# A change to a kernel

A Trainium2 kernel in Tile. Each change is traced through the code before it is run; then its result is given, and at the end why.

## The inputs

From the reference program:

~~~python
D_MODEL = 2048
BATCH = 1
SEQ = 256
DEPTH = 1
DIL_PAIRS = ((128, 1), (512, 4), (2048, 16))
N_GROUPS = len(DIL_PAIRS)
A_HEADS = 8
A_HEAD_DIM = 128
A_WIDTH = A_HEADS * A_HEAD_DIM
A_SPAN = 128
A_BLOCK = 128
G_HEADS = 4
G_DK = D_MODEL // 2
G_DV = D_MODEL
G_HK = G_DK // G_HEADS
G_HV = G_DV // G_HEADS
G_RANK = 16
G_TAU = 16.0
G_CHUNK = 64
N_BUCKETS = 32
MAX_DIST = 2048
D_FF = 5632
CONV_W = 3
LN_EPS = 1e-5
ALPHA = (2 * DEPTH) ** 0.25
BETA = (8 * DEPTH) ** -0.25
IN_SIZES = (A_WIDTH,) * (3 * N_GROUPS) + (G_DK, G_DK, G_DV, G_DV, G_RANK, D_MODEL, D_MODEL)
IN_COLS = sum(IN_SIZES)
kernel_name = 'hybrid_dilated_gla_convffn'
_drawn_inputs = setup_inputs
def setup_inputs(seed: int = 0) -> dict:
    key = jax.random.key(seed)
    ks = jax.random.split(key, 20)
    def nrm(k, shape, scale):
        return jax.random.normal(k, shape, jnp.float32) * scale
    L = DEPTH
    return {
        'x': nrm(ks[0], (BATCH, SEQ, D_MODEL), 1.0),
        'w_in': nrm(ks[1], (L, D_MODEL, IN_COLS), D_MODEL ** -0.5),
        'gla_gate_w': nrm(ks[2], (L, G_RANK, G_DK), G_RANK ** -0.5),
        'gla_gate_b': nrm(ks[3], (L, G_DK), 0.1),
        'gla_norm_g': 1.0 + nrm(ks[4], (L, G_HV), 0.02),
        'w_proj_a': nrm(ks[5], (L, A_WIDTH, D_MODEL), A_WIDTH ** -0.5),
        'w_proj_b': nrm(ks[6], (L, G_DV, D_MODEL), G_DV ** -0.5),
        'w_out': nrm(ks[7], (L, D_MODEL, D_MODEL), BETA * D_MODEL ** -0.5),
        'rel_bias': nrm(ks[8], (N_BUCKETS, N_GROUPS * A_HEADS), 0.5),
        'ln1_g': 1.0 + nrm(ks[9], (L, D_MODEL), 0.02),
        'ln1_b': nrm(ks[10], (L, D_MODEL), 0.02),
        'ffn_w_gate': nrm(ks[11], (L, D_MODEL, D_FF), D_MODEL ** -0.5),
        'ffn_w_up': nrm(ks[12], (L, D_MODEL, D_FF), D_MODEL ** -0.5),
        'ffn_conv_w': nrm(ks[13], (L, CONV_W, D_FF), CONV_W ** -0.5),
        'ffn_conv_b': nrm(ks[14], (L, D_FF), 0.02),
        'ffn_w_down': nrm(ks[15], (L, D_FF, D_MODEL), BETA * D_FF ** -0.5),
        'ln2_g': 1.0 + nrm(ks[16], (L, D_MODEL), 0.02),
        'ln2_b': nrm(ks[17], (L, D_MODEL), 0.02),
    }
def setup_inputs(seed=0):
    import zlib
    import numpy as np
    out = dict(_drawn_inputs(seed))
    spreads = {}
    factors = {'gla_gate_w': 3.372,
     'gla_gate_b': 8.0,
     'gla_norm_g': 23.999,
     'ln1_g': 2.671,
     'ln1_b': 2.724,
     'ffn_conv_b': 8.0,
     'ln2_g': 8.409,
     'ln2_b': 8.202,
     'rel_bias': 3.457}
    for name, (base, spread) in spreads.items():
        noise = np.random.default_rng([zlib.crc32(name.encode()), seed]).standard_normal(out[name].shape)
        drawn = base * np.exp(spread * noise) if base else spread * noise
        out[name] = __import__('jax').numpy.asarray(drawn.astype(out[name].dtype))
    for name, factor in factors.items():
        out[name] = (out[name] * factor).astype(out[name].dtype)
    return out
~~~

## The kernel

This version passes the check below. Parts that the changes do not touch are left out, as marked.

~~~python
import math
from contextlib import ExitStack
import numpy as np
import concourse.bass as bass
import concourse.tile as tile
from concourse import mybir
from concourse._compat import with_exitstack
from concourse.masks import make_identity
F32 = mybir.dt.float32
F32R = mybir.dt.float32r
AF = mybir.ActivationFunctionType
ALU = mybir.AluOpType
AX = mybir.AxisListType
P = 128
S = 256
D = 2048
NH = 8
HD = 128
GH = 4
DFF = 5632
NF = DFF // P
RANK = 16
CH = 64
DILS = (1, 4, 16)
SPAN = 128
NBUCKET = 32
MAXDIST = 2048
EPS = 1e-5
# ... lines 29 to 35 stand in the diff
C_GR = C_GV + 2048
C_GL = C_GR + 2048
C_MA = C_GL + RANK
C_MB = C_MA + D
# ... lines 40 to 44 left out
P_CB = P_CW + 3 * NF
NPAR = P_CB + NF
@with_exitstack
# ... lines 48 to 59 stand in the diff
            nc.scalar.preload_act_table_set(name)
    loaded = nc.scalar.preload_act_table_set(ACT_LN_EXP)
# ... lines 62 to 77 stand in the diff
    def mbank(name):
        n_blk[0] += 1
        return psm.tile([P, 512], F32, tag="psm", name=f"{name}_{n_blk[0]}")
    one = cpool.tile([P, 1], F32, name="one")
# ... lines 82 to 112 stand in the diff
                f()
            c = slice(k * n, (k + 1) * n)
            nc.sync.dma_start(raw[:, c], wp[i, :, c])
            split(hi[:, c], lo[:, c], raw[:, c])
        return hi, lo
    side = []
    def pump(n=1):
        for _ in range(n):
            if side:
                side.pop(0)()
# ... lines 123 to 139 stand in the diff
        ps = mbank(name)
        for kc in range(nk):
            nc.tensor.matmul(ps, parts(kc)[0], opnd(kc), start=(kc == 0), stop=False)
# ... lines 143 to 160 stand in the diff
        for w, ps in zip(ws, pss):
# ... lines 162 to 180 stand in the diff
        nc.vector.tensor_tensor(dst, ps[:, S:], a, op=ALU.add)
    def a_part(ps, xo, hi, lo, t, first, last):
        h, l = xo if isinstance(xo, tuple) else (xo[:, :S], xo[:, S:])
        xh = h[:, t * P : (t + 1) * P]
        xl = l[:, t * P : (t + 1) * P]
# ... lines 186 to 195 stand in the diff
                for t in range(2):
# ... lines 197 to 213 stand in the diff
    prm = cpool.tile([P, NPAR], F32, name="prm")
    nc.gpsimd.dma_start(prm, par)
# ... lines 216 to 231 stand in the diff
    nc.sync.dma_start(rb, relb)
    def distances(g):
        o = blk("oh")[: NBUCKET + 1, :384]
        nc.sync.dma_start(o, onehot[:, g * 384 : (g + 1) * 384])
        def f():
            pb = bank("pbias")
            nc.tensor.matmul(pb[:NH, :384], rb[:, g * NH : (g + 1) * NH], o, start=True, stop=True)
            bv = blk("bv")
            nc.vector.tensor_copy(bv[:NH, :384], pb[:NH, :384])
            nc.sync.dma_start(bvs[:, g], bv[:NH, :384])
# ... lines 242 to 251 stand in the diff
            r = bvd[h]
            for q in range(0, P, 32):
                src = bass.AP(r.tensor, r.offset + 127 - q, [[383, 32], [32 * 384, 3], [1, S]])
                nc.gpsimd.dma_start(T[q : q + 32], src)
            st["T"] = T
        def scores(g):
# ... lines 258 to 272 stand in the diff
                s = st["s"][t]
                nm = few("nm", 1)
                nc.vector.tensor_reduce(nm, s, axis=AX.X, op=ALU.max, negate=True)
                l = few("l", 1)
                nc.scalar.activation(s, s, AF.Exp, bias=nm, accum_out=l)
                rl = few("rl", 1)
                nc.vector.reciprocal(rl, l)
                nc.vector.tensor_scalar_mul(s, s, rl)
            return f
        def turn(g):
            def f():
                pt = bank("ppt")
                s0, s1 = st["s"]
                nc.tensor.transpose(pt[:, 0:P], s0[:, g * P : (g + 1) * P], ident)
# ... lines 287 to 356 stand in the diff
    gll = tmp("gll", F32R)
    split(glh, gll, glr)
    places = [slice(r, r + RANK) for r in (0, 32, 64)]
    stack = slice(0, 64 + RANK)
# ... lines 361 to 373 left out
    for kc in range(16):
# ... lines 375 to 382 left out
    glp = tmp("glp", F32R)
    nc.scalar.activation(glp[stack], gl[stack], AF.Copy)
# ... lines 385 to 390 stand in the diff
            pz = bank("pz")
            z = blk("gz")
            for j in range(2):
                dt = 2 * h + j
                c = slice(j * S, (j + 1) * S)
                nc.tensor.matmul(pz[:, c], gws[h // 2][stack, (dt % 4) * P : (dt % 4 + 1) * P], glp[stack], start=True, stop=True)
                nc.scalar.activation(z[:, c], pz[:, c], AF.Identity, bias=pc(P_GB + dt))
            a = blk("ga")
            nc.scalar.activation(a, z, AF.Abs)
            nc.scalar.activation(a, a, AF.Exp, scale=-1.0)
            nc.scalar.activation(a, a, AF.Ln, bias=one)
            nc.vector.scalar_tensor_tensor(z, z, 0.0, a, op0=ALU.min, op1=ALU.subtract)
            c = blk("gc")
            nc.vector.tensor_tensor_scan(c, rmask, z, 0.0, op0=ALU.mult, op1=ALU.add)
            st["c"] = c
        def decay():
# ... lines 407 to 412 left out
            d = blk("gz")
            d4 = d.rearrange("p (n t) -> p n t", t=CH)
            last = c4[:, :, CH - 1 : CH].to_broadcast([P, 8, CH])
            nc.vector.tensor_tensor(d4, last, c4, op=ALU.subtract)
# ... lines 417 to 423 stand in the diff
            grp = lambda g: xk[g // 3][:, :, g % 3]
            v = lambda a: a.rearrange("p (j n t) -> p j n t", j=2, t=CH)
            k4, i4, n4, e14 = v(k), v(e2), v(e3), v(e1)
            tt = lambda o, a, b: nc.vector.tensor_tensor(o, a, b, op=ALU.mult)
# ... lines 428 to 437 left out
            qx = tmp("qx")
            q4, qx4 = v(q), qx.rearrange("p (j n t) -> p j n t", j=2, t=CH)
            nc.scalar.activation(qx4[:, :, 0], q4[:, :, 2], AF.Copy)
            tt(qx4[:, :, 1], q4[:, :, 3], l2)
# ... lines 442 to 448 stand in the diff
                    x = qx[:, j * P : (j + 1) * P] if n == 2 else q[:, j * S + c * CH : j * S + (c + 1) * CH]
                    nc.tensor.matmul(
                        pa[:, col : col + n * CH],
                        xk[grp // 3][:, j, grp % 3].rearrange("p a t -> p (a t)"),
# ... lines 453 to 458 left out
                av, av, [[0, 2], [1, P]], ALU.is_ge, 0.0, base=0, channel_multiplier=-1
            )
# ... lines 461 to 471 stand in the diff
                nc.scalar.activation(rs, ss, AF.Ln, scale=1.0 / 512, bias=eps)
# ... lines 473 to 495 stand in the diff
    def by_pairs(pairs):
        def opnd(kc):
# ... lines 498 to 543 stand in the diff
        rs = few("rs1", 1)
        nc.scalar.activation(rs, mv[:, 1:2], AF.Ln, bias=eps)
        nc.scalar.activation(rs, rs, AF.Exp, scale=-0.5)
        ms = few("ms", 1)
# ... lines 548 to 559 stand in the diff
            summed = nc.vector.bn_stats(stats[t][:, n, :], r)
    norm = [mean_and_scale(t) for t in range(2)]
# ... lines 562 to 568 stand in the diff
            r = R[t][n]
            nc.scalar.activation(r, r, AF.Identity, scale=rs, bias=ms)
        for k in range(0, 4, 2):
            pt = bank("pt")
            x1 = blk("x1f")
# ... lines 574 to 580 left out
            hi, lo = X1[n][:, k : k + 2, :S], X1[n][:, k : k + 2, S:]
# ... lines 582 to 587 left out
        def f():
            a = ACC[t][n]
            nc.gpsimd.tensor_tensor(a, a, row(2, n), op=ALU.mult)
            nc.gpsimd.tensor_tensor(a, a, row(3, n), op=ALU.add)
        return f
    side.extend(gain(n, t) for n in range(4) for t in range(2))
    f0 = 0
    x1op = lambda kc: xkc(X1, kc)
    for part, nf in enumerate(FSPLIT):
# ... lines 597 to 608 stand in the diff
            w = lambda i: pc(P_CW + i * NF + f)
            nc.scalar.activation(c, g[:, 0:S], AF.Identity, scale=w(0), bias=pc(P_CB + f))
            nc.vector.scalar_tensor_tensor(c, g[:, 1 : S + 1], w(1), c, op0=ALU.mult, op1=ALU.add)
            nc.vector.scalar_tensor_tensor(c, g[:, 2 : S + 2], w(2), c, op0=ALU.mult, op1=ALU.add)
            sg = tmp("sg")
# ... lines 614 to 636 stand in the diff
                    nc.vector.scalar_tensor_tensor(a, a, 1.0 if part else ALPHA, two[i][t], op0=ALU.mult, op1=ALU.add)
                    if last:
                        nc.vector.bn_stats(stats[t][:, n + i, :], a)
# ... lines 640 to 642 left out
    for t in range(2):
        mean, rs, ms = norm[t]
        for n in range(4):
            a = ACC[t][n]
            o = out[t * P : (t + 1) * P, n * 512 : (n + 1) * 512]
            if n == 0:
                nc.scalar.activation(a, a, AF.Identity, scale=rs, bias=ms)
                nc.gpsimd.tensor_tensor(a, a, G2[n], op=ALU.mult)
                nc.gpsimd.tensor_tensor(a, a, B2[n], op=ALU.add)
            else:
# ... lines 653 to 700 stand in the diff
    half = NBUCKET // 2
    for g, dil in enumerate(DILS):
        d = dil * dist
        big = half + (
# ... lines 705 to 717 left out
def _layout(i):
    f = lambda k: np.asarray(i[k])
    w_in = f("w_in")[0]
    cw = f("ffn_conv_w")[0]
    par = np.concatenate(
        [_columns(f("gla_gate_b")[0]), _columns(f("gla_norm_g")[0]), _columns(f("ln1_g")[0]), _columns(f("ln1_b")[0])]
        + [_columns(cw[k]) for k in range(3)] + [_columns(f("ffn_conv_b")[0])],
# ... lines 725 to 734 stand in the diff
        "par": par,
        "relb": np.concatenate([f("rel_bias"), np.ones((1, 24), np.float32)]),
# ... lines 737 to 740 left out
        "xk": f("x")[0],
    }
# ... lines 743 to 749 stand in the diff
        arrays[f"in_{name}"] = a
        args.append(nc.dram_tensor(f"in_{name}", a.shape, mybir.dt.from_np(a.dtype), kind="ExternalInput").ap())
    out = nc.dram_tensor("out_0", (S, D), F32, kind="ExternalOutput").ap()
# ... lines 753 to 756 left out
~~~

## The check

Each version is built for the chip and then run in the instruction-level simulator with its race detector on. The run must end, and the outputs must be finite and agree with the reference within bounds. A version can fail by a data race, a semaphore race, a deadlock, NaN or inf, wrong values, a read of memory that it has not written, or a refusal by the build. The simulator fills memory that was never written with NaN and refuses most reads of bytes that still belong to an earlier tile. Tile gives a tile its slot at its first write; tiles of one tag take their slots in the order in which the code first writes them, while other ready work may be reordered; a deadlock over slots is found when the kernel is built. The race detector takes semaphore waits and drains, with what follows from them, as order. Queue order serves between TensorE's matmuls and transposes, except in the row-tile case below; on another engine it does not order a compute instruction's write after an earlier compute instruction's read, whatever the distance. It also counts as data races, when nothing orders them, two engines on one PSUM bank and 32-partition quadrant, reads included; two matmuls from different row tiles of one tiling mode into one bank and quadrant; and two Pool instructions in which different Q7 cores both read or both write the same 16 partitions, the cores being counted from each operand's start partition. A wait on an engine's compute instruction covers its earlier compute instructions. Most reads of SBUF or PSUM bytes last written under another tensor's name are refused, padding included.

## Change 1, to the kernel above

~~~diff
--- before.py
+++ after.py
@@ -29,7 +29,7 @@
 ALPHA = 2.0 ** 0.25
 TAU = 16.0
 NEG = -1e30
-FSPLIT = (20, 20, 4)
+FSPLIT = (16, 16, 8, 4)
 C_GQ = 9216
 C_GK = C_GQ + 1024
 C_GV = C_GK + 1024
@@ -48,12 +48,14 @@
 def hybrid_layer(ctx: ExitStack, tc: tile.TileContext, wp, xt, wgl, gw, par, relb, onehot, rows, xk, out):
     nc = tc.nc
     cpool = ctx.enter_context(tc.tile_pool(name="cpool", bufs=1))
-    wpool = ctx.enter_context(tc.tile_pool(name="wpool", bufs=2))
-    bpool = ctx.enter_context(tc.tile_pool(name="bpool", bufs=1))
-    tpool = ctx.enter_context(tc.tile_pool(name="tpool", bufs=2))
-    psm = ctx.enter_context(tc.tile_pool(name="psm", bufs=4, space=bass.MemoryType.PSUM))
-    psx = ctx.enter_context(tc.tile_pool(name="psx", bufs=4, space=bass.MemoryType.PSUM))
+    wpool = ctx.enter_context(tc.tile_pool(name="wpool", bufs=3))
+    xpool = ctx.enter_context(tc.tile_pool(name="xpool", bufs=8))
+    psm = ctx.enter_context(tc.tile_pool(name="psm", bufs=2, space=bass.MemoryType.PSUM))
+    psc = ctx.enter_context(tc.tile_pool(name="psc", bufs=4, space=bass.MemoryType.PSUM))
+    psx = ctx.enter_context(tc.tile_pool(name="psx", bufs=2, space=bass.MemoryType.PSUM))
     dpool = ctx.enter_context(tc.tile_pool(name="dpool", bufs=1, space=bass.MemoryType.DRAM))
+    early = ExitStack()
+    now = [early.enter_context(tc.tile_pool(name="early", bufs=1)), (15, 6, 4)]
     ACT_LN_EXP = "natural_log_exp_and_others"
     def act_set(name, after):
         with tc.issue_after(after.ins):
@@ -62,16 +64,31 @@
     n_blk = [0]
     def blk(name, dt=F32):
         n_blk[0] += 1
-        return bpool.tile([P, 512], dt, tag="blk", name=f"{name}_{n_blk[0]}", bufs=NBLK)
+        return now[0].tile([P, 512], dt, tag="blk", name=f"{name}_{n_blk[0]}", bufs=now[1][0])
     def tmp(name, dt=F32):
         n_blk[0] += 1
-        return tpool.tile([P, S], dt, tag="tmp", name=f"{name}_{n_blk[0]}", bufs=NTMP)
+        return now[0].tile([P, S], dt, tag="tmp", name=f"{name}_{n_blk[0]}", bufs=now[1][1])
     def big(name, shape, dt=F32):
         n_blk[0] += 1
-        return tpool.tile([P, *shape], dt, tag="big", name=f"{name}_{n_blk[0]}", bufs=7)
+        return now[0].tile([P, *shape], dt, tag="big", name=f"{name}_{n_blk[0]}", bufs=now[1][2])
+    def cbank(name):
+        n_blk[0] += 1
+        return psc.tile([P, 512], F32, tag="psc", name=f"{name}_{n_blk[0]}")
+    def res(name, dt=F32R):
+        n_blk[0] += 1
+        return xpool.tile([P, 4, 512], dt, tag="res", name=f"{name}_{n_blk[0]}")
+    def spill(name, src):
+        n_blk[0] += 1
+        d = dpool.tile(list(src.shape), F32, name=f"{name}_{n_blk[0]}")
+        nc.gpsimd.dma_start(d, src)
+        return d
+    def fetch(name, d, make=None):
+        b = (make or blk)(name)
+        nc.gpsimd.dma_start(b, d)
+        return b
     def few(name, n, bufs=4):
         n_blk[0] += 1
-        return tpool.tile([P, n], F32, tag=name, name=f"{name}_{n_blk[0]}", bufs=bufs)
+        return now[0].tile([P, n], F32, tag=name, name=f"{name}_{n_blk[0]}", bufs=bufs)
     def bank(name):
         n_blk[0] += 1
         return psx.tile([P, 512], F32, tag="psx", name=f"{name}_{n_blk[0]}")
@@ -82,31 +99,28 @@
     nc.vector.memset(one, 1.0)
     eps = cpool.tile([P, 1], F32, name="eps")
     nc.gpsimd.memset(eps, EPS)
-    n_piece = [0]
-    def split(hi, lo, src, engine=nc.vector):
+    def split(hi, lo, src):
         nc.scalar.activation(hi, src, AF.Copy)
-        engine.tensor_tensor(lo, src, hi.bitcast(F32), op=ALU.subtract)
-    def piece_in_blocks(i, on_pool=None):
-        ws = []
-        if on_pool is not None:
-            raws = wpool.tile([P, 2048], F32, tag="raw", name=f"raw_{i}", bufs=3)
-            nc.sync.dma_start(raws, wp[i])
-        for c in range(4):
-            cols = slice(c * 512, (c + 1) * 512)
-            if on_pool is None:
-                raw = blk("braw")
-                nc.sync.dma_start(raw, wp[i, :, cols])
-            else:
-                raw = raws[:, cols]
-            ws.append((blk("bhi", F32R), blk("blo", F32R)))
-            split(*ws[-1], raw, nc.gpsimd if c in (on_pool or ()) else nc.vector)
-        return ws
-    def piece(before=(None,)):
-        i = n_piece[0]
-        n_piece[0] += 1
-        raw = wpool.tile([P, 2048], F32, tag="raw", name=f"raw_{i}", bufs=3)
-        hi = wpool.tile([P, 2048], F32R, tag="whi", name=f"whi_{i}")
-        lo = wpool.tile([P, 2048], F32R, tag="wlo", name=f"wlo_{i}")
+        nc.vector.tensor_tensor(lo, src, hi.bitcast(F32), op=ALU.subtract)
+    def raw_tile(i, tag="raw", bufs=2):
+        return wpool.tile([P, 2048], F32, tag=tag, name=f"{tag}_{i}", bufs=bufs)
+    def load(i, *tag):
+        raw = raw_tile(i, *tag)
+        nc.sync.dma_start(raw, wp[i])
+        return raw
+    def two_parts(raw):
+        n_blk[0] += 1
+        hi = wpool.tile([P, 2048], F32R, tag="whi", name=f"whi_{n_blk[0]}")
+        lo = wpool.tile([P, 2048], F32R, tag="wlo", name=f"wlo_{n_blk[0]}", bufs=2)
+        split(hi, lo, raw)
+        return hi, lo
+    def piece(i, before=(None,)):
+        if len(before) == 1:
+            return two_parts(load(i))
+        raw = raw_tile(i)
+        n_blk[0] += 1
+        hi = wpool.tile([P, 2048], F32R, tag="whi", name=f"whi_{n_blk[0]}")
+        lo = wpool.tile([P, 2048], F32R, tag="wlo", name=f"wlo_{n_blk[0]}", bufs=2)
         n = 2048 // len(before)
         for k, f in enumerate(before):
             if f is not None:
@@ -123,17 +137,22 @@
     def drain():
         while side:
             side.pop(0)()
-    def xtiles(name):
-        return [bpool.tile([P, 4, 512], F32R, tag="xhl", name=f"{name}_{j}", bufs=4) for j in range(4)]
-    X = xtiles("x")
+    X = [res("x") for _ in range(4)]
+    XR = [None] * 8
     def load_x(j):
+        xr = blk("xraw")
+        nc.sync.dma_start(xr, xt[:, j * 512 : (j + 1) * 512])
+        k = slice(2 * (j % 2), 2 * (j % 2) + 2)
+        XR[j] = xr.rearrange("p (k t) -> p k t", k=2)
+        split(X[j // 2][:, k, :S], X[j // 2][:, k, S:], XR[j])
+    def pair_of_x(j):
         def f():
-            xr = blk("xraw")
-            nc.sync.dma_start(xr, xt[:, j * 512 : (j + 1) * 512])
-            k = slice(2 * (j % 2), 2 * (j % 2) + 2)
-            xv = xr.rearrange("p (k t) -> p k t", k=2)
-            split(X[j // 2][:, k, :S], X[j // 2][:, k, S:], xv)
+            load_x(2 * j)
+            load_x(2 * j + 1)
         return f
+    def quarter(xs, kc, t):
+        x = xs[kc // 4][:, kc % 4]
+        return x[:, t * P : (t + 1) * P], x[:, S + t * P : S + (t + 1) * P]
     def xkc(xs, kc):
         return xs[kc // 4][:, kc % 4, :]
     def b_tile(name, parts, opnd, nk):
@@ -143,18 +162,12 @@
         for kc in range(nk):
             nc.tensor.matmul(ps[:, S:], parts(kc)[1], opnd(kc)[:, :S], start=False, stop=(kc == nk - 1))
         return ps
-    def b16(name, opnd, cuts=1):
-        hi, lo = piece((None,) * cuts)
-        sl = lambda kc: (hi[:, kc * P : (kc + 1) * P], lo[:, kc * P : (kc + 1) * P])
-        return b_tile(name, sl, opnd, 16)
-    def b16_three(names, opnd, second):
-        by_cols = lambda hi, lo: lambda kc: [a[:, kc * P : (kc + 1) * P] for a in (hi, lo)]
-        ws = [by_cols(*piece((None,) * 4))]
-        by_blk = lambda b: lambda kc: [a[:, (kc % 4) * P : (kc % 4 + 1) * P] for a in b[kc // 4]]
-        ws.append(by_blk(second))
-        ws.append(by_blk(piece_in_blocks(n_piece[0] + 1, (0, 1))))
-        n_piece[0] += 2
-        pss = [mbank(n) for n in names]
+    by_cols = lambda ws: lambda kc: [a[:, kc * P : (kc + 1) * P] for a in ws]
+    def b16(name, opnd, i, before=(None,)):
+        return b_tile(name, by_cols(piece(i, before)), opnd, 16)
+    def b16_three(names, opnd, idx):
+        ws = [by_cols(piece(i)) for i in idx]
+        pss = [cbank(n) for n in names]
         for kc in range(16):
             for w, ps in zip(ws, pss):
                 nc.tensor.matmul(ps, w(kc)[0], opnd(kc), start=(kc == 0), stop=False)
@@ -162,19 +175,6 @@
             for kc in range(16):
                 nc.tensor.matmul(ps[:, S:], w(kc)[1], opnd(kc)[:, :S], start=False, stop=(kc == 15))
         return pss
-    def halves(a):
-        return a.rearrange("p (a c) -> p a c", a=2)
-    def evacuate(name, pss, parts=False):
-        out = []
-        for ps in pss:
-            if parts:
-                two = blk(name, F32R), blk(name, F32R)
-                split(*two, ps)
-                out.append(two)
-            else:
-                out.append(blk(name))
-                nc.scalar.activation(out[-1], ps, AF.Copy)
-        return out
     def b_sum(ps, dst):
         a = tmp("pa")
         nc.scalar.activation(a, ps[:, :S], AF.Copy)
@@ -186,10 +186,10 @@
         nc.tensor.matmul(ps, xh, hi, start=first, stop=False)
         nc.tensor.matmul(ps, xh, lo, start=False, stop=False)
         nc.tensor.matmul(ps, xl, hi, start=False, stop=last)
-    def a_chunk(name, opnd, nk, first=None, n_pump=1):
-        pss = [mbank(f"{name}_t{t}") for t in range(2)]
+    def a_chunk(name, opnd, nk, i, n_pump=1):
+        pss = [cbank(f"{name}_t{t}") for t in range(2)]
         for k0 in range(0, nk, 4):
-            hi, lo = piece(first(k0 // 4)) if first else piece()
+            hi, lo = piece(i + k0 // 4)
             for k in range(4):
                 kc = k0 + k
                 w = slice(k * 512, (k + 1) * 512)
@@ -197,17 +197,104 @@
                     a_part(pss[t], opnd(kc), hi[:, w], lo[:, w], t, kc == 0, kc == nk - 1)
             pump(n_pump)
         return pss
-    def a_pair_by_half(name, opnd, second):
-        hi, lo = piece()
-        n_piece[0] += 1
-        cols = [slice(k * 512, (k + 1) * 512) for k in range(4)]
-        pcs = [[(hi[:, c], lo[:, c]) for c in cols], second]
-        pss = [[mbank(f"{name}_t{t}") for t in range(2)] for _ in pcs]
+    def a_pair_by_half(name, opnd, idx):
+        pcs = [piece(i) for i in idx]
+        pss = [[cbank(f"{name}_t{t}") for t in range(2)] for _ in pcs]
         for t in range(2):
-            for ws, ps in zip(pcs, pss):
+            for (hi, lo), ps in zip(pcs, pss):
                 for k in range(4):
-                    a_part(ps[t], opnd(k), *ws[k], t, k == 0, k == 3)
+                    w = slice(k * 512, (k + 1) * 512)
+                    a_part(ps[t], opnd(k), hi[:, w], lo[:, w], t, k == 0, k == 3)
         return pss
+    def combine(xs, raw):
+        out = [res(f"comb{i}") for i in range(4)]
+        for j in range(4):
+            n_blk[0] += 1
+            f = [tmp("comb").rearrange("p (k t) -> p k t", k=2) for _ in range(4)]
+            (a11, a21), (a12, a22) = ([raw[h][:, :, t * P : (t + 1) * P] for t in range(2)] for h in (j, j + 4))
+            tt = nc.vector.tensor_tensor
+            tt(f[0], a21, a22, op=ALU.subtract)
+            tt(f[1], f[0], a11, op=ALU.subtract)
+            tt(f[2], a11, a21, op=ALU.subtract)
+            tt(f[3], a12, f[1], op=ALU.add)
+            for o, x in zip(out, f):
+                v = o.rearrange("p a (b c) -> p (a b) c", c=S)[:, 2 * j : 2 * j + 2]
+                split(v[:, :, :P], v[:, :, P:], x)
+        return out
+    def comb_quarter(c, kc):
+        x = c[:, kc // 2, (kc % 2) * S : (kc % 2 + 1) * S]
+        return x[:, :P], x[:, P:]
+    def seven(name, xs, comb, i, store):
+        st = {}
+        a11 = lambda kc: quarter(xs, kc, 0)
+        a12 = lambda kc: quarter(xs, kc + 8, 0)
+        a22 = lambda kc: quarter(xs, kc + 8, 1)
+        z, s2, s3, s4 = ((lambda kc, c=c: comb_quarter(comb[c], kc)) for c in range(4))
+        def part(ps, a, raw, p, first):
+            hi, lo = two_parts(raw)
+            for w, which in ((hi, 0), (hi, 1), (lo, 0)):
+                for k in range(4):
+                    kc = 4 * p + k
+                    nc.tensor.matmul(
+                        ps, a(kc)[which], w[:, k * 512 : (k + 1) * 512],
+                        start=(first and w is hi and which == 0 and kc == 0),
+                        stop=(w is lo and kc == 7), skip_group_check=not first,
+                    )
+        def product(ps, a, raws, first=True):
+            for p, raw in enumerate(raws):
+                part(ps, a, raw, p, first)
+        tt = nc.vector.tensor_tensor
+        def add(a, b):
+            tt(a, a, b, op=ALU.add)
+        def get(k):
+            return load(i + k, "quarter", 6)
+        def p1():
+            st["T"] = [get(0), get(1)]
+            st["A"] = cbank(name + "A")
+            product(st["A"], a11, st["T"])
+            st["s"] = blk("s")
+            nc.scalar.activation(st["s"], st["A"], AF.Copy)
+        def p5():
+            st["B12"] = [get(2), get(3)]
+            for a, b in zip(st["T"], st["B12"]):
+                add(a, b)
+            st["D"] = cbank(name + "D")
+            product(st["D"], z, st["T"])
+        def p67(p):
+            def f():
+                if not p:
+                    st["B22"] = []
+                    st["B"], st["E"] = cbank(name + "B"), cbank(name + "E")
+                b = get(4 + p)
+                st["B22"].append(b)
+                add(st["T"][p], b)
+                part(st["B"], s2, st["T"][p], p, True)
+                add(st["B12"][p], b)
+                part(st["E"], s3, st["B12"][p], p, True)
+                if p:
+                    add(st["s"], st["B"])
+                    st["u"], c22 = blk("u"), blk("c22")
+                    tt(st["u"], st["s"], st["E"], op=ALU.add)
+                    tt(c22, st["D"], st["u"], op=ALU.subtract)
+                    store(1, 1, c22)
+            return f
+        def p3():
+            product(st["D"], s4, st["B22"], first=False)
+            tt(st["s"], st["D"], st["s"], op=ALU.subtract)
+            store(0, 1, st["s"])
+        def p4():
+            st["B21"] = [get(6), get(7)]
+            for a, b in zip(st["T"], st["B21"]):
+                add(a, b)
+            product(st["E"], a22, st["T"])
+            add(st["u"], st["E"])
+            store(1, 0, st["u"])
+        def p2():
+            product(st["A"], a12, st["B21"], first=False)
+            c = blk("c11")
+            nc.scalar.activation(c, st["A"], AF.Copy)
+            store(0, 0, c)
+        return [p1, p5, p67(0), p67(1), p3, p4, p2]
     xop = lambda kc: xkc(X, kc)
     ident = cpool.tile([P, P], F32, name="ident")
     make_identity(nc, ident)
@@ -216,16 +303,6 @@
     pc = lambda c: prm[:, c : c + 1]
     ones = cpool.tile([P, P], F32, name="ones")
     nc.gpsimd.memset(ones, 1.0)
-    rmask = cpool.tile([P, 512], F32, name="rmask")
-    nc.gpsimd.memset(rmask, 1.0)
-    nc.gpsimd.memset(rmask.rearrange("p (c t) -> p c t", t=CH)[:, :, 0:1], 0.0)
-    NG = cpool.tile([P, 512], F32, name="NG")
-    nc.gpsimd.dma_start(NG, rows[4:5, :512].to_broadcast([P, 512]))
-    gbufs = []
-    for i in range(3):
-        g = cpool.tile([P, S + 2], F32, name=f"gbuf{i}")
-        nc.gpsimd.memset(g[:, 0:2], 0.0)
-        gbufs.append(g)
     bvs = dpool.tile([NH, 3, 384], F32, name="bvs")
     bvd = dpool.tile([NH, 3, 32, 384], F32, name="bvd")
     rb = cpool.tile([NBUCKET + 1, 24], F32, name="rb")
@@ -242,10 +319,10 @@
         return f
     def copies():
         nc.sync.dma_start(bvd, bvs[:, :, None, :].to_broadcast([NH, 3, 32, 384]))
-    side.extend([lambda: None] * 4 + [distances(g) for g in range(3)] + [copies])
+    side.extend([distances(g) for g in range(3)] + [copies])
     scale = HD ** -0.5
     YA = [None] * NH
-    def attend(h, qk, vs, hp, hv):
+    def attend(h, qk):
         st = {}
         def bias():
             T = big("bias", (3, S))
@@ -258,15 +335,14 @@
             def f():
                 if not g:
                     st["s"] = blk("s0")[:, :384], big("s1", (768,))
-                q, k = (x[hp] for x in qk[g])
+                q, k = qk[g][:, :S], qk[g][:, S:]
+                ps = bank("ps")
                 for t in range(2):
                     n = (t + 1) * P
-                    ps = bank("ps")
-                    nc.tensor.matmul(ps[:, : 2 * n], q[:, t * P : (t + 1) * P], halves(k)[:, :, :n], start=True, stop=False)
-                    nc.tensor.matmul(ps[:, n : 2 * n], q[:, S + t * P : S + (t + 1) * P], k[:, :n], start=False, stop=True)
+                    pt = ps[:, t * P : t * P + n]
+                    nc.tensor.matmul(pt, q[:, t * P : (t + 1) * P], k[:, :n], start=True, stop=True)
                     s = st["s"][t][:, g * n : (g + 1) * n]
-                    for part, rest in ((ps[:, n : 2 * n], st["T"][:, g, S - n :]), (ps[:, :n], s)):
-                        nc.vector.scalar_tensor_tensor(s, part, scale, rest, op0=ALU.mult, op1=ALU.add)
+                    nc.vector.scalar_tensor_tensor(s, pt, scale, st["T"][:, g, S - n :], op0=ALU.mult, op1=ALU.add)
             return f
         def soft(t):
             def f():
@@ -287,70 +363,103 @@
                 for kt in range(2):
                     c = g * S + kt * P
                     nc.tensor.transpose(pt[:, (kt + 1) * P : (kt + 2) * P], s1[:, c : c + P], ident)
-                p = big("pT", (2, 384), F32R)
-                split(p[:, 0], p[:, 1], pt[:, :384])
+                p = blk("pT")[:, :384]
+                nc.scalar.activation(p, pt[:, :384], AF.Copy)
                 st["p", g] = p
             return f
         def mix(g):
             def f():
                 if not g:
-                    st["po"] = bank("po")
+                    st["po"] = bank("po")[:, :S]
                 po, p = st["po"], st["p", g]
-                v0, v1 = ([a[:, hv * P : (hv + 1) * P] for a in vs[g][t]] for t in range(2))
-                nc.tensor.matmul(po, v0[0], p[:, :, :S], start=(g == 0), stop=False)
-                nc.tensor.matmul(po[:, S:], v0[1], p[:, 0, :S], start=False, stop=False)
-                nc.tensor.matmul(halves(po)[:, :, P:], v1[0], p[:, :, S:], start=False, stop=False)
-                nc.tensor.matmul(po[:, S + P :], v1[1], p[:, 0, S:], start=False, stop=(g == 2))
+                v0, v1 = (st["v"][:, g, t] for t in range(2))
+                nc.tensor.matmul(po, v0, p[:, :S], start=(g == 0), stop=False)
+                nc.tensor.matmul(po[:, P:], v1, p[:, S:], start=False, stop=(g == 2))
                 if g == 2:
-                    f32 = tmp("yaf")
-                    b_sum(po, f32)
-                    y = blk("ya", F32R)
-                    split(y[:, :S], y[:, S:], f32)
-                    YA[h] = y
+                    y = tmp("ya")
+                    nc.scalar.activation(y, po, AF.Copy)
+                    YA[h] = spill("yas", y)
             return f
-        return bias, [scores(g) for g in range(3)], [soft(0), soft(1), turn(0), turn(1), mix(0), turn(2), mix(1), mix(2)]
-    def both(a, b):
-        for x, y in zip(a, b):
-            side.extend([x, y])
-    for half in range(2):
-        vs = []
-        for g in range(3):
-            starts = None
-            if half == 0 and g == 0:
-                starts = lambda j: [load_x(2 * j), None, load_x(2 * j + 1), None]
-            with tc.issue_after(loaded.ins):
-                pss = a_chunk("v", xop, 16, starts, n_pump=1 + half)
-            vs.append(evacuate("v", pss, parts=True))
-        for pr in range(2):
-            qk = []
-            st = [attend(4 * half + 2 * pr + j, qk, vs, j, 2 * pr + j) for j in range(2)]
+        def values():
+            st["v"] = big("v", (3, 2, HD))
             for g in range(3):
-                two = []
-                for which in range(2):
-                    hl = []
-                    for j in range(2):
-                        ps = b16("qk", xop)
-                        f = tmp("qkf")
-                        b_sum(ps, f)
-                        hl.append(blk("qk", F32R))
-                        split(hl[j][:, :S], hl[j][:, S:], f)
-                        pump()
-                    two.append(hl)
-                qk.append(two)
-                if not g:
-                    both(st[0][:1], st[1][:1])
-                both(st[0][1][g : g + 1], st[1][1][g : g + 1])
-            both(st[0][2], st[1][2])
-    GK, GQ, GV = [], [], []
-    for dst in (GK, GQ):
+                src = VS[g][h // 4][:, :, (h % 4) * HD : (h % 4 + 1) * HD]
+                nc.gpsimd.dma_start(st["v"][:, g], src)
+        return bias, [scores(g) for g in range(3)], [soft(0), soft(1), turn(0), turn(1), values, mix(0), turn(2), mix(1), mix(2)]
+    VS = [[dpool.tile([P, 2, 512], F32, name=f"vs_{g}_{half}") for half in range(2)] for g in range(3)]
+    GKQ = [[None] * GH for _ in range(2)]
+    GV, GR = ([[None] * 2 for _ in range(GH)] for _ in range(2))
+    M = [[[None] * 2 for _ in range(4)] for _ in range(2)]
+    tiles = []
+    def gkq(which, h):
+        st = {}
+        def f(j, before=(None,)):
+            def g():
+                ps = b16("gqk", xop, AT["gkq", which] + 2 * h + j, before)
+                if not j:
+                    st["b"] = blk("gqk")
+                b_sum(ps, st["b"][:, j * S : (j + 1) * S])
+                if j:
+                    GKQ[which][h] = spill("gkqs", st["b"])
+            return g
+        return f
+    for which in range(2):
         for h in range(GH):
-            b = blk("gqk")
-            for j in range(2):
-                ps = b16("gqk", xop)
-                b_sum(ps, b[:, j * S : (j + 1) * S])
-                pump(2)
-            dst.append(b)
-    drain()
+            f = gkq(which, h)
+            first = not tiles
+            tiles.append(f(0, [pair_of_x(j) for j in range(4)] if first else (None,)))
+            tiles.append(f(1))
+    def head(h):
+        qk = [None] * 3
+        bias, scores, rest = attend(h, qk)
+        def f(g, which):
+            def t():
+                ps = b16("qk", xop, AT["qk", h] + 2 * g + which)
+                if not which:
+                    qk[g] = blk("qk")
+                b_sum(ps, qk[g][:, which * S : (which + 1) * S])
+                if which:
+                    if not g:
+                        side.append(bias)
+                    side.append(scores[g])
+                    if g == 2:
+                        side.extend(rest)
+            return t
+        return [f(g, which) for g in range(3) for which in range(2)]
+    for h in range(NH):
+        tiles.extend(head(h))
+    def to_v(g):
+        def f(t, n, c):
+            nc.gpsimd.dma_start(VS[g][n][:, t], c)
+        return f
+    def to(table, u):
+        def f(t, n, c):
+            table[2 * u + n][t] = spill("sp", c)
+        return f
+    with tc.issue_after(loaded.ins):
+        tiles.pop(0)()
+    comb = []
+    tiles.pop(0)()
+    comb.extend(combine(X, XR))
+    steps = []
+    for g in range(3):
+        steps.extend(seven("v", X, comb, AT["v", g], to_v(g)))
+    for u in range(4):
+        steps.extend(seven("m", X, comb, AT["m", u], to(M[u // 2], u % 2)))
+    for u in range(2):
+        steps.extend(seven("gv", X, comb, AT["gv", u], to(GV, u)))
+    late = []
+    for u in range(2):
+        late.extend(seven("gr", X, comb, AT["gr", u], to(GR, u)))
+    ratio = len(tiles) / len(steps)
+    done = 0
+    for n, step in enumerate(steps):
+        step()
+        pump()
+        while done < (n + 1) * ratio and tiles:
+            tiles.pop(0)()
+            done += 1
+            pump()
     glr = tmp("glr")
     nc.gpsimd.dma_start(glr, wgl)
     glh = tmp("glh", F32R)
@@ -385,6 +494,11 @@
     r = places[2]
     nc.vector.tensor_tensor(glp[r], gl[r], glp[r].bitcast(F32), op=ALU.subtract)
     O = [[] for _ in range(GH)]
+    rmask = blk("rmask")
+    nc.gpsimd.memset(rmask, 1.0)
+    nc.gpsimd.memset(rmask.rearrange("p (c t) -> p c t", t=CH)[:, :, 0:1], 0.0)
+    NG = blk("ng")
+    nc.gpsimd.dma_start(NG, rows[4:5, :512].to_broadcast([P, 512]))
     def gla(h):
         st = {}
         def gate():
@@ -417,7 +531,8 @@
             nc.scalar.activation(d, d, AF.Exp, scale=1.0 / TAU)
             st["e1"], st["e2"], st["e3"] = e1, e2, d
         def keys():
-            q, k = GQ[h], GK[h]
+            q, k = (fetch("gq", GKQ[i][h]) for i in (1, 0))
+            st["q"] = q
             e1, e2, e3 = st["e1"], st["e2"], st["e3"]
             nc.vector.scalar_tensor_tensor(q, q, 256.0 ** -0.5, e1, op0=ALU.mult, op1=ALU.mult)
             xk = [big("xk", (2, 3, 2, CH)) for _ in range(2)]
@@ -442,7 +557,7 @@
             st["qx"] = qx
             st["xk"] = xk
         def att():
-            xk, q, qx = st["xk"], GQ[h], st["qx"]
+            xk, q, qx = st["xk"], st["q"], st["qx"]
             pa = bank("patt")
             for grp, c, n, col in ((0, 0, 1, 0), (1, 1, 1, 64), (2, 2, 2, 128), (3, 2, 1, 256), (4, 3, 1, 320)):
                 for j in range(2):
@@ -461,11 +576,12 @@
             st["a"] = a
         def outs():
             a = st["a"]
+            gv = [fetch("gv", d) for d in GV[h]]
             for t in range(2):
                 po = bank("pgo")
-                nc.tensor.matmul(po, a[:, t * P : (t + 1) * P], GV[h][0], start=True, stop=(t == 0))
+                nc.tensor.matmul(po, a[:, t * P : (t + 1) * P], gv[0], start=True, stop=(t == 0))
                 if t:
-                    nc.tensor.matmul(po, a[:, S:384], GV[h][1], start=False, stop=True)
+                    nc.tensor.matmul(po, a[:, S:384], gv[1], start=False, stop=True)
                 ss = few("ss", 1)
                 nc.scalar.activation(blk("sq"), po, AF.Square, accum_out=ss)
                 rs = few("rs", 1)
@@ -473,23 +589,32 @@
                 nc.scalar.activation(rs, rs, AF.Exp, scale=-0.5)
                 o = blk("o")
                 nc.vector.scalar_tensor_tensor(o, po, rs, NG, op0=ALU.mult, op1=ALU.mult)
-                O[h].append(o)
+                O[h].append(spill("os", o))
         return [gate, decay, keys, att], outs
     for h in range(GH):
         stages, o = gla(h)
-        side.extend(stages)
-        GV.append(evacuate("gv", a_chunk("gv", xop, 16, n_pump=2)))
-        side.append(o)
+        side.extend([*stages, o])
+    for step in late:
+        step()
+        pump(2)
     drain()
+    early.close()
+    now[:] = ctx.enter_context(tc.tile_pool(name="late", bufs=1)), (17, 10, 1)
+    gbufs = []
+    for i in range(3):
+        g = now[0].tile([P, S + 2], F32, name=f"gbuf{i}")
+        nc.gpsimd.memset(g[:, 0:2], 0.0)
+        gbufs.append(g)
     def transposed(name, n, halves_of_tokens):
         out = []
+        r = res(name)
         for k in range(0, 4, 2):
             pt = bank("pt")
             for i in range(2):
                 for t, src in enumerate(halves_of_tokens):
                     c = i * S + t * P
                     nc.tensor.transpose(pt[:, c : c + P], src[:, (k + i) * P : (k + i + 1) * P], ident)
-            two = blk(name, F32R), blk(name, F32R)
+            two = r[:, k], r[:, k + 1]
             split(*two, pt)
             out.append(two)
         return out
@@ -498,46 +623,56 @@
             c = slice((kc % 2) * S, (kc % 2 + 1) * S)
             return tuple(x[:, c] for x in pairs[kc // 2])
         return opnd
+    YA2 = [res("ya") for _ in range(2)]
+    for h in range(NH):
+        y = YA2[h // 4][:, h % 4]
+        split(y[:, :S], y[:, S:], fetch("yaf", YA[h], tmp))
+    yop = lambda kc: YA2[kc // 4][:, kc % 4]
     OB = []
-    for h in range(GH):
-        pss = a_chunk("gr", xop, 16)
-        g = []
+    def gated_out(h):
+        def f():
+            g = []
+            for t in range(2):
+                x, o = fetch("gr", GR[h][t]), fetch("o", O[h][t])
+                sg = blk("sg")
+                nc.scalar.activation(sg, x, AF.Sigmoid)
+                nc.vector.tensor_tensor(sg, sg, x, op=ALU.mult)
+                nc.vector.tensor_tensor(sg, sg, o, op=ALU.mult)
+                g.append(sg)
+            OB.extend(transposed("ob", h, g))
+        return f
+    side.extend(gated_out(h) for h in range(GH))
+    last_gate = []
+    def gate(br, n, t):
+        g = fetch("m", M[br][n][t])
+        last_gate[:] = [nc.scalar.activation(g, g, AF.Sigmoid)]
+        return g
+    ya = []
+    for n in range(4):
+        g = [gate(0, n, t) for t in range(2)]
+        pss = a_chunk("yp", yop, 8, AT["pa"] + 2 * n)
         for t in range(2):
-            sg = blk("sg")
-            nc.scalar.activation(sg, pss[t], AF.Sigmoid)
-            nc.vector.tensor_tensor(sg, sg, pss[t], op=ALU.mult)
-            nc.vector.tensor_tensor(sg, sg, O[h][t], op=ALU.mult)
-            g.append(sg)
-        side.append(lambda h=h, g=g: OB.extend(transposed("ob", h, g)))
+            nc.vector.tensor_tensor(g[t], g[t], pss[t], op=ALU.mult)
+        ya.append(g)
+    drain()
     YT = []
-    yop = lambda kc: YA[kc]
     for n in range(4):
-        gate = []
-        for br in range(2):
-            pss = a_chunk("m", xop, 16)
-            gate.append([])
-            for t in range(2):
-                sg = blk("sg")
-                gated = nc.scalar.activation(sg, pss[t], AF.Sigmoid)
-                gate[br].append(sg)
-        pss = a_chunk("yp", yop, 8)
+        g = [gate(1, n, t) for t in range(2)]
+        pss = a_chunk("pb", by_pairs(OB), 16, AT["pb"] + 4 * n)
         for t in range(2):
-            nc.vector.tensor_tensor(gate[0][t], gate[0][t], pss[t], op=ALU.mult)
-        pss = a_chunk("pb", by_pairs(OB), 16)
-        for t in range(2):
-            y = gate[1][t]
+            y = g[t]
             nc.vector.tensor_tensor(y, y, pss[t], op=ALU.mult)
-            nc.vector.tensor_tensor(y, y, gate[0][t], op=ALU.add)
-        side.append(lambda n=n, y=gate[1]: YT.extend(transposed("yt", n, y)))
+            nc.vector.tensor_tensor(y, y, ya[n][t], op=ALU.add)
+        side.append(lambda n=n, y=g: YT.extend(transposed("yt", n, y)))
     drain()
-    act_set(ACT_LN_EXP, gated)
-    def row(i, n):
-        b = blk("row")
+    act_set(ACT_LN_EXP, last_gate[0])
+    def row(i, n, b=None):
+        b = blk("row") if b is None else b
         src = rows[i : i + 1, n * 512 : (n + 1) * 512].to_broadcast([P, 512])
         nc.gpsimd.dma_start(b, src)
         return b
     R = [[], []]
-    stats = [tpool.tile([P, 4, 6], F32, tag=f"st{t}", name=f"st{t}", bufs=1) for t in range(2)]
+    stats = [now[0].tile([P, 4, 6], F32, tag=f"st{t}", name=f"st{t}", bufs=1) for t in range(2)]
     def mean_and_scale(t):
         mv = few("mv", 2)
         nc.vector.bn_aggr(mv, stats[t].rearrange("p a b -> p (a b)"))
@@ -548,12 +683,10 @@
         nc.vector.scalar_tensor_tensor(ms, mv[:, 0:1], -1.0, rs, op0=ALU.mult, op1=ALU.mult)
         return mv[:, 0:1], rs, ms
     for n in range(4):
-        if n == 2:
-            up0 = piece_in_blocks(n_piece[0] + 9)
         for t in range(2):
             R[t].append(blk("r"))
             nc.gpsimd.dma_start(R[t][n], xk[t * P : (t + 1) * P, n * 512 : (n + 1) * 512])
-        pss = a_chunk("wo", by_pairs(YT), 16)
+        pss = a_chunk("wo", by_pairs(YT), 16, AT["wo"] + 4 * n)
         for t in range(2):
             r = R[t][n]
             nc.vector.scalar_tensor_tensor(r, r, ALPHA, pss[t], op0=ALU.mult, op1=ALU.add)
@@ -562,7 +695,7 @@
     keep = bank("keep")
     for _ in range(4):
         nc.tensor.matmul(keep, ones, R[1][2], start=True, stop=True)
-    X1 = xtiles("x1")
+    X1 = [res("x1") for _ in range(4)]
     for n in range(4):
         for t in range(2):
             _, rs, ms = norm[t]
@@ -597,12 +730,14 @@
         last = part == len(FSPLIT) - 1
         H = []
         if last:
-            G2, B2 = ([row(i, n) for n in range(4)] for i in range(2))
-            last_piece = piece_in_blocks(n_piece[0] + 2 * nf + 3)
+            rows2 = [res("ln2", F32) for _ in range(2)]
+            G2, B2 = ([row(i, n, rows2[i][:, n]) for n in range(4)] for i in range(2))
         for f in range(f0, f0 + nf):
             if f == 0:
-                early = dict(zip("gun", b16_three(("fg", "fu", "fg"), x1op, up0)))
-            ps = early["g"] if f == 0 else early["n"] if f == 1 else b16("fg", x1op)
+                first = AT["fgu"]
+                three = dict(zip("gun", b16_three(("fg", "fu", "fg"), x1op, (first, first + 1, first + 2))))
+            at = AT["fgu"] + 2 * f
+            ps = three["g"] if f == 0 else three["n"] if f == 1 else b16("fg", x1op, at)
             g = gbufs[f % 3]
             b_sum(ps, g[:, 2:])
             c = tmp("gr")
@@ -614,23 +749,25 @@
             gated = nc.scalar.activation(sg, c, AF.Silu)
             if f == 1:
                 with tc.issue_after(held.ins):
-                    ps = b16("fu", x1op, 1)
+                    ps = b16("fu", x1op, at + 1)
             else:
-                ps = early["u"] if f == 0 else b16("fu", x1op)
+                ps = three["u"] if f == 0 else b16("fu", x1op, at + 1)
             u = tmp("yb")
             b_sum(ps, u)
             nc.vector.tensor_tensor(u, u, sg, op=ALU.mult)
-            hb = blk("h", F32R)
+            if (f - f0) % 4 == 0:
+                H.append(res("h"))
+            hb = H[-1][:, f % 4]
             split(hb[:, :S], hb[:, S:], u)
-            H.append(hb)
             pump()
         drain()
-        hk = lambda kc: H[kc]
+        hk = lambda kc: H[kc // 4][:, kc % 4]
         for n in range(0, 4, 2):
+            at = [AT["wd", part] + (n + i) * nf // 4 for i in range(2)]
             if last and n == 2:
-                two = a_pair_by_half("wd", hk, last_piece)
+                two = a_pair_by_half("wd", hk, at)
             else:
-                two = [a_chunk("wd", hk, nf) for _ in range(2)]
+                two = [a_chunk("wd", hk, nf, i) for i in at]
             for t in range(2):
                 for i in range(2):
                     a = ACC[t][n + i]
@@ -653,48 +790,55 @@
                 nc.vector.scalar_tensor_tensor(a, a, mean, G2[n], op0=ALU.subtract, op1=ALU.mult)
                 nc.vector.scalar_tensor_tensor(a, a, rs, B2[n], op0=ALU.mult, op1=ALU.add)
             (nc.scalar if (t, n) == (1, 0) else nc.sync).dma_start(o, a)
-NBLK = 38
-NTMP = 12
 def _by_rows(w, c, n):
     k = w.shape[0] // P
     return w[:, c : c + n].reshape(k, P, n).transpose(1, 0, 2).reshape(P, k * n)
-def _pieces(w_in, w_proj_a, w_proj_b, w_out, gate, up, down):
-    out = []
-    b = lambda w, c: out.append(_by_rows(w, c, P))
-    def a(w, c):
-        for k in range(0, w.shape[0], 512):
-            out.append(_by_rows(w[k : k + 512], c, 512))
-    for half in range(2):
+def _stream():
+    out, at = [], {}
+    def b(w, c, rows=2048):
+        out.append((w, 0, rows, c, P))
+    def a(w, c, first, rows):
+        for k in range(first, first + rows, 512):
+            out.append((w, k, 512, c, 512))
+    def seven(w, c0, c1):
+        for h, c in ((0, c0), (0, c1), (1, c1), (1, c0)):
+            a(w, c, 1024 * h, 1024)
+    for which, c in enumerate((C_GK, C_GQ)):
+        at["gkq", which] = len(out)
+        for i in range(8):
+            b("w_in", c + i * P)
+    for h in range(NH):
+        at["qk", h] = len(out)
         for g in range(3):
-            a(w_in, g * 3072 + 2048 + half * 512)
-        for pr in range(2):
-            for g in range(3):
-                for which in range(2):
-                    for j in range(2):
-                        b(w_in, g * 3072 + which * 1024 + (4 * half + 2 * pr + j) * P)
-    for c in (C_GK, C_GQ):
-        for i in range(8):
-            b(w_in, c + i * P)
-    for h in range(GH):
-        a(w_in, C_GV + h * 512)
-    for h in range(GH):
-        a(w_in, C_GR + h * 512)
-    for n in range(4):
-        a(w_in, C_MA + n * 512)
-        a(w_in, C_MB + n * 512)
-        a(w_proj_a, n * 512)
-        a(w_proj_b, n * 512)
-    for n in range(4):
-        a(w_out, n * 512)
+            for which in range(2):
+                b("w_in", g * 3072 + which * 1024 + h * P)
+    for g in range(3):
+        at["v", g] = len(out)
+        seven("w_in", g * 3072 + 2048, g * 3072 + 2560)
+    for u in range(4):
+        at["m", u] = len(out)
+        c = (C_MA, C_MB)[u // 2] + (u % 2) * 1024
+        seven("w_in", c, c + 512)
+    for name, c in (("gv", C_GV), ("gr", C_GR)):
+        for u in range(2):
+            at[name, u] = len(out)
+            seven("w_in", c + u * 1024, c + u * 1024 + 512)
+    for name, w, rows in (("pa", "w_proj_a", 1024), ("pb", "w_proj_b", 2048), ("wo", "w_out", 2048)):
+        at[name] = len(out)
+        for n in range(4):
+            a(w, n * 512, 0, rows)
+    at["fgu"] = len(out)
+    for f in range(NF):
+        b("ffn_w_gate", f * P)
+        b("ffn_w_up", f * P)
     f0 = 0
-    for nf in FSPLIT:
-        for f in range(f0, f0 + nf):
-            b(gate, f * P)
-            b(up, f * P)
+    for part, nf in enumerate(FSPLIT):
+        at["wd", part] = len(out)
         for n in range(4):
-            a(down[f0 * P : (f0 + nf) * P], n * 512)
+            a("ffn_w_down", n * 512, f0 * P, nf * P)
         f0 += nf
-    return np.stack(out)
+    return out, at
+STREAM, AT = _stream()
 def _bucket_rows():
     out = np.zeros((NBUCKET + 1, 3, 384), np.float32)
     dist = np.arange(SPAN + 1, dtype=np.int64)
@@ -725,10 +869,7 @@
         axis=1,
     )
     return {
-        "wp": _pieces(
-            w_in, f("w_proj_a")[0], f("w_proj_b")[0], f("w_out")[0],
-            f("ffn_w_gate")[0], f("ffn_w_up")[0], f("ffn_w_down")[0],
-        ),
+        "wp": np.stack([_by_rows(f(w)[0][r : r + n], c, m) for w, r, n, c, m in STREAM]),
         "xt": f("x")[0].T.reshape(16, P, S).transpose(1, 0, 2).reshape(P, 16 * S),
         "wgl": _by_rows(w_in, C_GL, RANK),
         "gw": f("gla_gate_w")[0],
@@ -743,7 +884,7 @@
 def kernel(**inputs):
     import concourse.bacc as bacc
     from concourse.bass_utils import run_bass_kernel_spmd
-    nc = bacc.Bacc("TRN2", target_bir_lowering=False, num_devices=1)
+    nc = bacc.Bacc("TRN2", target_bir_lowering=False, num_devices=1, dynamic_dma_scratch_size=4096)
     arrays, args = {}, []
     for name, a in _layout(inputs).items():
         a = np.ascontiguousarray(a)
~~~

### Trace

1. Hunks in order.
 - FSPLIT becomes (16, 16, 8, 4).
 - Pools: `wpool`, `xpool` (8 `res` tiles), PSUM `psm` 2, `psc` 4, `psx` 2; `early`, later `late`, hold `blk`/`tmp`/`big`/`few`.
 - Helpers `cbank`, `res`, `spill`, `fetch`; `piece(i)` takes an explicit index; new tag `quarter`, 6 bufs.
 - `load_x` keeps raw x in `XR`; `combine` and `seven` form products from quarters.
 - Attention uses plain F32, and values pass through DRAM `VS`.
 - `tiles` and `steps` are interleaved; q, k, v, gates and outputs spill to DRAM.
 - The late phase fetches the gates and outputs; OB, YT, X1, H and the LN2 rows move to `res`.
 - `_stream` builds `STREAM` and `AT`; DMA scratch is 4096.

2. PSUM: 2 + 4 + 2 = 8 banks, each tile 2 KiB. This fits.

3. SBUF, in bytes per partition. `wpool`: raw 2×8192, quarter 6×8192, whi 3×8192, wlo 2×8192 = 106496. `xpool`: 8×8192 = 65536. `early`: 15×2048 + 6×1024 + 4×3072 = 49152. Sum 221184. Printed `cpool`: ident 512, ones 512, prm 220×4 = 880 (896 padded), rb 96, two small ones 64 = 2080. `few`: five tags ×4×32 = 640. Total 223904. The Trainium skill gives 224 KiB active less the descriptor scratch; with 4096 that leaves about 220 KiB. The margin is about 1,200. Could `gws`, whose allocation is left out, be in `cpool`? The old pools sum to 57344 + 110592 + 33792 = 201728, plus cpool 9344 and small ones 1216 = 212288 of about 212,800, so 4 KiB more had no room there. `late`: 34816 + 10240 + 3168 + about 576 = 48800, below `early`. Fits.

4. Are spill tiles sharing one slot? `d = dpool.tile(..., name=f"{name}_{n_blk[0]}")` has no tag and bufs=1. The old `g = cpool.tile(..., name=f"gbuf{i}")` had three live tiles under one variable in a bufs=1 pool and passed, so a given name separates them. Each spill gets its own name.

5. Algebra of `seven`. f0 = A21−A22 = z, s2 = z−A11, s3 = A11−A21, s4 = A12+z−A11. D = z(B11+B12). s = A11B11 + s2(B11+B12+B22). u = s + s3(B12+B22) = A21B11 − A22B11 − A22(B12+B22). D − u = A21B12 + A22B22, correct for `store(1, 1, c22)`. With D += s4·B22, D − s = A11B12 + A12B22, correct. u + A22(B11+B12+B22+B21) = A21B11 + A22B21, correct. A accumulates A11B11 + A12B21, correct.

6. Piece order: `for h, c in ((0, c0), (0, c1), (1, c1), (1, c0))` gives B11 at 0,1, B12 at 2,3, B22 at 4,5, B21 at 6,7, matching `get(0)` to `get(7)`. `to(table, u)` writes `table[2 * u + n][t]`, matching column base u·1024 plus n·512. `AT["m", u]` splits as u//2 and u%2, both sides.

7. Accumulation bits. A is stopped in p1, read by ScalarE, then continued in p2 with start=False. Does anything clear its bits between? The bank stays with tile A until p2, and D, B, E own the other three `psc` banks. The skill says engine reads leave the bits alone and that a matmul without first_mm adds where they are set. In `part`, start is only at hi, which 0, kc 0, so p=1 (kc 4..7) adds. D is continued the same way in p3. E in p4 uses first=True after u has read it. Both continued groups set `skip_group_check`. Closed.

8. Slots of `quarter`: T 2, B12 2, B22 2 = 6 at p67(1); B21 takes two after B12's last use. The next seven's T comes after p4. No cycle.

9. Shapes in `combine`: XR[j] is [P,2,256], quarters [P,2,128], tmp viewed k=2 gives the same. `v` is [P,8,256] at 2j, halves :P and P:. `comb_quarter` reads kc//2, (kc%2)·256, the same place. Four tmps per j of 6 slots. Live blk then: 8 XR + 3 `oh` + 1 gqk = 12 of 15.

10. Is `VS` written before `values` reads it? There are 62 tiles and 63 steps, so done = n+1 up to the end. Head 0 occupies tiles 14..19, and `rest` is appended at n=19. The v steps are n=0..20. Pumps at n=20 take soft(0) and soft(1), at n=21 turn(0) and turn(1), and `values` comes at n=22. Step 20 stored the last (0,0) quarter of g=2. Closed by a margin of two steps; later heads come later. `copies` is pumped by n=1, before the first bias near n=15.

11. Side backlog: 13 items per head against 12 pumps, so each head after the first adds one. FIFO keeps `big` to T, s1, v = 3 of 4. blk: about 5 qk, s0, two or three pT, s, u, c22, under 15.

12. Attention: `pt = ps[:, t*P : t*P+n]` gives columns 0..127 and 128..383 in one bank. The second start clears bits, not data, and group 0 is complete. DVE's read against PE's next write to the bank is ordered by the same-bank dependency within a tensor. `mix`: po[:, :256] sets bits, then po[:, P:] adds. Both operands are F32. psx: po plus turn(2)'s bank = 2.

13. GLA: GKQ is spilled in tiles 0..15, GV in the steps before. q = GKQ[1], k = GKQ[0], matching C_GK first. Persistent rmask, NG and (if blk) two gws, plus q, k, e1, e2, e3, plus s, u, c22 = 12 of 15. Some tmp allocations are left out and are not judged.

14. `early.close()` follows `drain()`. Later code reads O, GR, M and YA only through `fetch`, and ident, prm, ones from cpool. gbufs get their two zero columns by memset in `late`, and b_sum writes the rest. No stale early tile is read.

15. `res` slots: X 4 + comb 4 = 8. YA2 2 + OB 4 = 6. OB 4 + YT 4 = 8 after YA2 is done. YT 4 + X1 4 = 8. X1 4 + H 4 = 8. Last part X1 4 + rows2 2 + H 1 = 7. f0 is 0, 16, 32, 40, all multiples of 4, so `H[-1][:, f % 4]` starts at 0.

16. `b16_three` makes three lo tiles with wlo bufs=2. Is that a cycle? lo3 needs lo1 released, which needs PE's lo pass on ps1, preceded by the hi passes of all three. hi3 has a slot (whi 3) and is written from raw3, which waits only for raw1's split. So the hi passes and lo1's reads do not depend on lo3. No cycle; the scheduler may emit lo3's subtract later.

17. Late blk: ya 8 + gates 2 + gated_out's x, o and two sg = 14 of 17; second loop 8 + 2 + 2 = 12; R takes 8. wd indices `(n + i) * nf // 4` match nf/4 pieces per n, and `a_pair_by_half` uses one piece each with nf=4.

18. DVE additions read at most one PSUM input each (`D - u`, `s + B`, `D - s`), so they are legal. Spills go SBUF to DRAM in F32, without a cast.

19. Weighing: no printed line gives a fault. The nearest risks are the SBUF margin of about 1,200 bytes, closed by the 4096 scratch, and wlo's two slots, closed by step 16. The riskiest new access is `values` reading `VS`, closed by step 10. The forecast is a pass, with residual doubt over unseen allocations.

Verdict before the run: it passes the check (chance of passing: 77 in 100).

### Result

The version passed the check. It also gave the right result on a Trainium2 chip.

## Why change 1 passed

A near version deadlocked:

~~~text
DeadlockException: Deadlock detected!
Tile raw_4_72_527 (needed by I-528, InstDMACopy from kernel.py::105) is waiting for a slot of tag 'raw' of pool 'wpool' (bufs=6); all of that tag's slots are held by raw_64_47_305, raw_65_47_307, raw_66_59_397, raw_67_59_399, raw_68_68_486, raw_69_68_488.
If the tiles on a line above must be live at the same time, raise bufs= for their tag or give some of them another tag.
  line 881, in kernel: with tile.TileContext(nc) as tc:
~~~

From that version to this one (the hunks that bear on the fault; 8 others are left out):

~~~diff
--- before.py
+++ after.py
@@ -99,8 +103,8 @@
         nc.scalar.activation(hi, src, AF.Copy)
         nc.vector.tensor_tensor(lo, src, hi.bitcast(F32), op=ALU.subtract)
-    def raw_tile(i):
-        return wpool.tile([P, 2048], F32, tag="raw", name=f"raw_{i}_{n_blk[0]}", bufs=6)
-    def load(i):
-        raw = raw_tile(i)
+    def raw_tile(i, tag="raw", bufs=2):
+        return wpool.tile([P, 2048], F32, tag=tag, name=f"{tag}_{i}", bufs=bufs)
+    def load(i, *tag):
+        raw = raw_tile(i, *tag)
         nc.sync.dma_start(raw, wp[i])
         return raw
@@ -227,60 +231,69 @@
         a22 = lambda kc: quarter(xs, kc + 8, 1)
         z, s2, s3, s4 = ((lambda kc, c=c: comb_quarter(comb[c], kc)) for c in range(4))
-        def product(ps, a, raws, first, last):
+        def part(ps, a, raw, p, first):
+            hi, lo = two_parts(raw)
+            for w, which in ((hi, 0), (hi, 1), (lo, 0)):
+                for k in range(4):
+                    kc = 4 * p + k
+                    nc.tensor.matmul(
+                        ps, a(kc)[which], w[:, k * 512 : (k + 1) * 512],
+                        start=(first and w is hi and which == 0 and kc == 0),
+                        stop=(w is lo and kc == 7), skip_group_check=not first,
+                    )
+        def product(ps, a, raws, first=True):
             for p, raw in enumerate(raws):
-                hi, lo = two_parts(raw)
-                for w, part in ((hi, 0), (hi, 1), (lo, 0)):
-                    for k in range(4):
-                        kc = 4 * p + k
-                        nc.tensor.matmul(
-                            ps, a(kc)[part], w[:, k * 512 : (k + 1) * 512],
-                            start=(first and w is hi and part == 0 and kc == 0),
-                            stop=(last and w is lo and kc == 7),
-                        )
-        def add(dst, src):
-            for a, b in zip(dst, src):
-                nc.vector.tensor_tensor(a, a, b, op=ALU.add)
+                part(ps, a, raw, p, first)
         tt = nc.vector.tensor_tensor
+        def add(a, b):
+            tt(a, a, b, op=ALU.add)
+        def get(k):
+            return load(i + k, "quarter", 6)
         def p1():
-            st["T"] = [load(i), load(i + 1)]
-            st["A"] = mbank(name + "A")
-            product(st["A"], a11, st["T"], True, False)
+            st["T"] = [get(0), get(1)]
+            st["A"] = cbank(name + "A")
+            product(st["A"], a11, st["T"])
             st["s"] = blk("s")
             nc.scalar.activation(st["s"], st["A"], AF.Copy)
         def p5():
-            st["B12"] = [load(i + 2), load(i + 3)]
-            add(st["T"], st["B12"])
-            st["D"] = mbank(name + "D")
-            product(st["D"], z, st["T"], True, False)
-        def p6():
-            st["B22"] = [load(i + 4), load(i + 5)]
-            add(st["T"], st["B22"])
-            st["B"] = mbank(name + "B")
-            product(st["B"], s2, st["T"], True, False)
-            st["u1"] = blk("u1")
-            tt(st["u1"], st["s"], st["B"], op=ALU.add)
-        def p7():
-            add(st["B12"], st["B22"])
-            product(st["B"], s3, st["B12"], False, False)
-            u3 = blk("u3")
-            tt(u3, st["s"], st["B"], op=ALU.add)
-            tt(u3, st["D"], u3, op=ALU.subtract)
-            store(1, 1, u3)
+            st["B12"] = [get(2), get(3)]
+            for a, b in zip(st["T"], st["B12"]):
+                add(a, b)
+            st["D"] = cbank(name + "D")
+            product(st["D"], z, st["T"])
+        def p67(p):
+            def f():
+                if not p:
+                    st["B22"] = []
+                    st["B"], st["E"] = cbank(name + "B"), cbank(name + "E")
+                b = get(4 + p)
+                st["B22"].append(b)
+                add(st["T"][p], b)
+                part(st["B"], s2, st["T"][p], p, True)
+                add(st["B12"][p], b)
+                part(st["E"], s3, st["B12"][p], p, True)
+                if p:
+                    add(st["s"], st["B"])
+                    st["u"], c22 = blk("u"), blk("c22")
+                    tt(st["u"], st["s"], st["E"], op=ALU.add)
+                    tt(c22, st["D"], st["u"], op=ALU.subtract)
+                    store(1, 1, c22)
+            return f
         def p3():
-            product(st["D"], s4, st["B22"], False, True)
-            tt(st["u1"], st["D"], st["u1"], op=ALU.subtract)
-            store(0, 1, st["u1"])
+            product(st["D"], s4, st["B22"], first=False)
+            tt(st["s"], st["D"], st["s"], op=ALU.subtract)
+            store(0, 1, st["s"])
         def p4():
-            st["B21"] = [load(i + 6), load(i + 7)]
-            add(st["T"], st["B21"])
-            product(st["B"], a22, st["T"], False, True)
-            tt(st["s"], st["s"], st["B"], op=ALU.add)
-            store(1, 0, st["s"])
+            st["B21"] = [get(6), get(7)]
+            for a, b in zip(st["T"], st["B21"]):
+                add(a, b)
+            product(st["E"], a22, st["T"])
+            add(st["u"], st["E"])
+            store(1, 0, st["u"])
         def p2():
-            product(st["A"], a12, st["B21"], False, True)
+            product(st["A"], a12, st["B21"], first=False)
             c = blk("c11")
             nc.scalar.activation(c, st["A"], AF.Copy)
             store(0, 0, c)
-        return [p1, p5, p6, p7, p3, p4, p2]
+        return [p1, p5, p67(0), p67(1), p3, p4, p2]
     xop = lambda kc: xkc(X, kc)
     ident = cpool.tile([P, P], F32, name="ident")
~~~

The riskiest place is `seven`, whose raw quarters outlive a step while `tiles.pop(0)()` puts other pieces between the steps. T, B12 and B22 are six tiles, two of each. The near version loaded them and the interleaved pieces under one tag, `raw`, bufs=6. Its message lists raw_64 to raw_69, which are `AT["v", 0]` = 16 + 48 = 64 onward, exactly those six. The waiting raw_4 is the gkq piece run after `p6`, at n=2.

B12's last reader is `p7`, B22's is `p3` and T's is `p4`, all later in the code. They cannot run ahead: their `whi` and `wlo` tiles are first written after those of raw_4's piece, and tiles of one tag keep code order. That closes the cycle. The slot rule comes from the message and the check's text.

Here `get` uses `load(i + k, "quarter", 6)`, while `piece` uses `raw` with 2 slots, whose tiles are free after `split`. At `p67(1)` the quarters fill 6 of 6. `p4`'s two loads reuse B12's slots, whose last read lies in `p67`. So no piece's raw tile waits for a slot that a quarter holds.

The trace in hindsight. The forecast was right. Step 8 decided it: T 2, B12 2, B22 2 = 6, B21 in B12's slots. It counted only `quarter` and did not set it against the interleaved `piece` loads, where the near version died. Step 17 is false: "ya 8 + gates 2 + gated_out's x, o and two sg = 14". All four `gated_out` are pumped in n=0 and n=1, so their peak is 4 gate tiles plus 4 = 8; the later 8 already include the gates. Its 12 for the second loop is too high as well: `ya[0]` is free after n=0, so n=1 holds 6 of `ya`, the 2 tiles awaiting their transpose and 2 gates, and the peak is 10. Steps 3 and 13 rested on left-out allocations and step 4 on a guess about names. The pass settles that space sufficed, that the spill tiles do not collide, and that `wlo` with 2 slots builds.

To carry over. When long-lived tiles are held across steps with other work interleaved, count the slots of their tag together with every short-lived tile of the same tag first written before their last reader, and see whether that reader needs tiles ordered behind the waiting one.
